# A change to a kernel

A Trainium2 kernel in Tile. Each change is traced through the code before it is run; then its result is given, and at the end why.

## The inputs

From the reference program:

~~~python
D_MODEL = 2048
BATCH = 1
SEQ = 256
DEPTH = 1
HG_HEADS = 16
HG_KDIM = 128
HG_VDIM = 128
HG_WIDTH = HG_HEADS * HG_KDIM
HG_CHUNK = 64
ATTN_GROUPS = ((128, 1), (512, 4), (2048, 16))
ATTN_HEADS_PER_GROUP = 4
HEAD_DIM = 128
ATTN_WIDTH = len(ATTN_GROUPS) * ATTN_HEADS_PER_GROUP * HEAD_DIM
ATTN_OUT = ATTN_HEADS_PER_GROUP * HEAD_DIM
ROPE_THETA = 10000.0
D_FF = 5632
CONV_WIDTH = 3
NORM_EPS = 1e-6
NEG_INF = -1e30
IN_COLS = 4 * HG_WIDTH + 3 * ATTN_WIDTH + 2 * D_MODEL
kernel_name = "hybrid_hgrn2_dilated_attn_convffn"
_drawn_inputs = setup_inputs
def setup_inputs(seed: int = 0) -> dict:
    key = jax.random.key(seed)
    ks = jax.random.split(key, 14)
    nrm = jax.random.normal
    f32 = jnp.float32
    return {
        'x': nrm(ks[0], (BATCH, SEQ, D_MODEL), f32),
        'norm1_g': 1.0 + 0.02 * nrm(ks[1], (DEPTH, D_MODEL), f32),
        'w_in': nrm(ks[2], (DEPTH, D_MODEL, IN_COLS), f32) * D_MODEL ** -0.5,
        'hg_lb_param': 0.5 * nrm(ks[3], (DEPTH + 1, HG_WIDTH), f32),
        'hg_norm_g': 1.0 + 0.02 * nrm(ks[4], (DEPTH, HG_VDIM), f32),
        'w_proj_a': nrm(ks[5], (DEPTH, HG_WIDTH, D_MODEL), f32) * HG_WIDTH ** -0.5,
        'w_proj_b': nrm(ks[6], (DEPTH, ATTN_OUT, D_MODEL), f32) * ATTN_OUT ** -0.5,
        'w_out': nrm(ks[7], (DEPTH, D_MODEL, D_MODEL), f32) * D_MODEL ** -0.5,
        'norm2_g': 1.0 + 0.02 * nrm(ks[8], (DEPTH, D_MODEL), f32),
        'w_up': nrm(ks[9], (DEPTH, D_MODEL, 2 * D_FF), f32) * D_MODEL ** -0.5,
        'conv_w': nrm(ks[10], (DEPTH, CONV_WIDTH, 2 * D_FF), f32) * CONV_WIDTH ** -0.5,
        'conv_b': 0.01 * nrm(ks[11], (DEPTH, 2 * D_FF), f32),
        'w_down': nrm(ks[12], (DEPTH, D_FF, D_MODEL), f32) * D_FF ** -0.5,
        'norm_f_g': 1.0 + 0.02 * nrm(ks[13], (D_MODEL,), f32),
    }
def setup_inputs(seed=0):
    import zlib
    import numpy as np
    out = dict(_drawn_inputs(seed))
    spreads = {}
    factors = {'norm1_g': 4.896,
     'hg_lb_param': 2.831,
     'hg_norm_g': 7.983,
     'norm2_g': 15.652,
     'conv_b': 30.554,
     'norm_f_g': 7.728}
    for name, (base, spread) in spreads.items():
        noise = np.random.default_rng([zlib.crc32(name.encode()), seed]).standard_normal(out[name].shape)
        drawn = base * np.exp(spread * noise) if base else spread * noise
        out[name] = __import__('jax').numpy.asarray(drawn.astype(out[name].dtype))
    for name, factor in factors.items():
        out[name] = (out[name] * factor).astype(out[name].dtype)
    return out
~~~

## The kernel

This version passes the check below. Parts that the changes do not touch are left out, as marked.

~~~python
import math
from collections import deque
from contextlib import ExitStack, contextmanager
import numpy as np
import concourse.bass as bass
import concourse.tile as tile
from concourse import mybir
from concourse._compat import with_exitstack
F32 = mybir.dt.float32
F32R = mybir.dt.float32r
U8 = mybir.dt.uint8
AF = mybir.ActivationFunctionType
ALU = mybir.AluOpType
AX = mybir.AxisListType
P = 128
T = 256
D = 2048
KD = D // P
NJ = D // 512
NH = 16
HG = 4
NGRP = NH // HG
C = HG * T
AG = 3
AH = 4
DFF = 5632
NFF = DFF // P
FB = 4
NBLK = NFF // FB
DOWN = {b: [(j, b - 2 - (b + 1) % 2, b - (b + 1) % 2) for j in ((0, 1) if b % 2 else (2, 3))] for b in range(3, NBLK)}
DOWN[1] = [(0, 0, 1), (1, 0, 1)]
DOWN[2] = [(2, 0, 1), (3, 0, 1)]
DOWN[NBLK - 1] += [(j, NBLK - 2, NBLK - 1) for j in range(NJ)]
UP_PAIRS = "SSPSSPSP"
EPS = 1e-6
UNIT = 16
HIDDEN_WAIT = 2
STAGES = 8
LOOKAHEAD = 2
SIDE_US = 1.8
ALIGN = 8
WARM = 12
START_X = {0: ((2, 4),), 1: ((4, 8),), 2: ((8, 12),), 3: ((12, 16),)}
def up_modes(b):
    return {0: "PPPSSPSP", 1: "SPPSSPSP", 2: "SPPSSPSP"}.get(b, UP_PAIRS)
BOTH = (0, 1)
def up_order(b):
    return {0: (0, 1, 2, 5, 3, 7, 4, 6), 1: (1, 0, 2, 3, 5, 4, 6, 7), 2: (1, 0, 2, 3, 5, 4, 6, 7)}.get(b, tuple(range(KD // 2)))
def stream_spec():
    spec, modes = [], {}
    def stat(name, col, k0, nk):
        for k in range(k0, k0 + nk):
            spec.append((name, k * P, col))
    def mov(name, col, k0, nk):
        for k in range(k0, k0 + nk):
            for c in range(4):
                spec.append((name, k * P, col + c * P))
    def pairs(name, n1, n2, k0, modes_of, order):
        for i in order:
            mode = modes_of[i]
            assert len(spec) % UNIT == 0
            k2, k1 = k0 + 2 * i, k0 + 2 * i + 1
            modes[len(spec) // UNIT] = mode
            blocks = [(k1, n1), (k2, n1), (k2, n2), (k1, n2)] if mode == "S" else [(k1, n1), (k2, n1), (k1, n2), (k2, n2)]
            for k, n in blocks:
                for c in range(4):
                    spec.append((name, k * P, n + c * P))
    o_q, o_f, o_i, o_g = 0, 2048, 4096, 6144
    o_aq, o_ak, o_av, o_ga, o_gb = 8192, 9728, 11264, 12800, 14848
    for k in range(KD):
        for base in (o_av, o_aq):
            for c in range(AH):
                spec.append(("w_in", k * P, base + c * P))
    for h in range(AH):
        stat("w_in", o_ak + h * P, 0, KD)
    for j in range(1, AG):
        for base in (o_aq, o_ak):
            for h in range(AH):
                stat("w_in", base + (j * AH + h) * P, 0, KD)
        mov("w_in", o_av + j * 512, 0, KD)
    for g in range(NGRP):
        for base in (o_f, o_q):
            for h in range(HG):
                stat("w_in", base + (g * HG + h) * P, 0, KD)
        mov("w_in", o_i + g * 512, 0, KD)
        mov("w_in", o_g + g * 512, 0, KD)
    for base in (o_ga, o_gb):
        for j in range(NJ):
            mov("w_in", base + j * 512, 0, KD)
    for j in range(NJ):
        mov("w_proj_b", j * 512, 0, AH)
        mov("w_proj_a", j * 512, 0, KD)
    for j in range(NJ):
        mov("w_out", j * 512, 0, KD)
    for b in range(NBLK):
        pairs("w_up", b * 512, DFF + b * 512, 0, up_modes(b), up_order(b))
        for j, b0, b1 in DOWN.get(b, ()):
            mov("w_down", j * 512, b0 * FB, (b1 - b0) * FB)
    for j in range(NJ):
        mov("w_down", j * 512, (NBLK - 1) * FB, FB)
    assert len(spec) % UNIT == 0
    return spec, modes
NUNITS = len(stream_spec()[0]) // UNIT
MODES = stream_spec()[1]
ADDS = sum(mode == "S" for mode in MODES.values())
ADD_FROM, ADD_SPAN = 44, 120
ORDER = np.concatenate([np.arange(P), np.arange(T - 1, P - 1, -1)])
def block_mask(b):
    p = np.arange(P)[:, None]
    m = np.repeat(np.arange(2), P // 2)[None, :]
    n = np.tile(np.repeat(np.arange(P // (2 * b)), b), 2)[None, :]
    return ((p // (2 * b) == n) & ((p // b) % 2 == m)).astype(np.float32)
LEVELS = (1, 2, 4, 8, 16, 32, 64)
def constants():
    half = P // 2
    inv = np.exp(np.float32(-math.log(10000.0)) * np.arange(half, dtype=np.float32) * np.float32(2.0 / P))
    ang = np.arange(T, dtype=np.float32)[:, None] * inv.astype(np.float32)[None, :]
    cos, sin = np.cos(ang).T, np.sin(ang).T
    rope = np.stack([np.concatenate([cos, cos], 0), np.concatenate([-sin, sin], 0)], 1).astype(np.float32)
    t, s = ORDER[:, None], ORDER[None, :]
    am = []
    for window, dil in ((128, 1), (512, 4), (2048, 16)):
        ok = (t >= s) & ((t - s) % dil == 0) & ((t - s) // dil <= window // dil)
        am.append(np.where(ok, 0.0, -1e30).astype(np.float32))
    levels = [block_mask(b) for b in LEVELS]
    return {
# ... lines 127 to 131 left out
PARAMS = [
    ("g2", KD), ("lb0", NH), ("lb1", NH), ("hn", 1),
    ("cw0", 2 * NFF), ("cw1", 2 * NFF), ("cw2", 2 * NFF), ("cb", 2 * NFF),
]
POFF = {}
# ... lines 137 to 140 left out
NPAR = _o
@with_exitstack
def hybrid_block(ctx, tc, x_p, x_t, weights, g1, gf, params, c_rope, c_mask0, c_mask1, c_level, out):
    nc = tc.nc
    vec, act, pe = nc.vector, nc.scalar, nc.tensor
    const = ctx.enter_context(tc.tile_pool(name="const", bufs=1))
    smp = ctx.enter_context(tc.tile_pool(name="smp", bufs=1))
    align = ctx.enter_context(tc.tile_pool(name="align", bufs=1))
    nc.gpsimd.memset(align.tile([P, ALIGN], F32, name="align"), 0.0)
    wp = ctx.enter_context(tc.tile_pool(name="wp", bufs=1))
    sb = ctx.enter_context(tc.tile_pool(name="sb", bufs=1))
    early = ExitStack()
    sbe = early.enter_context(tc.tile_pool(name="sbe", bufs=1))
    ps8 = ctx.enter_context(tc.tile_pool(name="ps8", bufs=1, space=bass.MemoryType.PSUM))
    turn = [0, 0]
    def w4(shape, name, dt=F32):
        return sb.tile([P] + list(shape), dt, tag="w4", name=name, bufs=18)
    def stage(name):
        return late["stage"].tile([P, 512], F32, tag="o2", name=name, bufs=6 if "pool" in late else STAGES - 2)
    def w1(name, n=T, dt=F32):
        return sbe.tile([P, n], dt, tag="w1", name=name, bufs=8)
    def e4(shape, name):
        return sbe.tile([P] + list(shape), F32, tag="e4", name=name, bufs=4)
    def small(shape, name, tag, bufs=2):
        return smp.tile([P] + list(shape), F32, tag=tag, name=name, bufs=bufs)
    def bank(i, name):
        return ps8.tile([P, 512], F32, tag=f"b{i}", name=name)
    def main_bank(name):
        turn[0] += 1
        return bank((turn[0] - 1) % 4, name)
    def side_bank(name):
        turn[1] += 1
        return bank(4 + (turn[1] - 1) % 4, name)
    g1s = const.tile([P, KD], F32, name="g1s")
    ones = const.tile([P, P], F32, name="ones")
    nc.gpsimd.memset(ones, 1.0)
    eps = const.tile([P, 1], F32, name="eps")
    nc.gpsimd.memset(eps, EPS)
    c15 = const.tile([P, 1], F32, name="c15")
    nc.gpsimd.memset(c15, 1.5)
    par = const.tile([P, NPAR], F32, name="par")
    rope = const.tile([P, 2, T], F32, name="rope")
    ident = const.tile([P, P], F32, name="ident")
    def pc(name, i=0):
        return par[:, POFF[name][0] + i : POFF[name][0] + i + 1]
    raws, splits, late = {}, {}, {}
    dram = ctx.enter_context(tc.tile_pool(name="dram", bufs=1, space=bass.MemoryType.DRAM))
    loaded, ready, to_add = [], {}, deque(sorted(u for u, mode in MODES.items() if mode == "S"))
    def add_blocks():
        if not to_add:
            return
        u = to_add.popleft()
        ready[u] = q = dram.tile([P, 512], F32, tag=f"q1_{u}", name=f"q1_{u}")
        b = [weights[u, :, i * 512 : (i + 1) * 512] for i in range(4)]
        with in_turn(loaded[-1]):
            nc.sync.dma_start(q, b[3])
        nc.gpsimd.dma_start(q, b[0], accum_op=ALU.add)
    ring = [0]
    last = [None, None]
    @contextmanager
    def in_turn(*instructions):
        with ExitStack() as stack:
            for i in instructions:
                stack.enter_context(tc.issue_after(i.ins))
            yield
    act.activation(small([1], "early", "tab", 1), eps, AF.Copy)
    xt = [w4([4, T], f"xt{q}") for q in range(4)]
    def load_x(k0, k1):
        for q in range(k0 // 4, (k1 - 1) // 4 + 1):
            a, b = max(k0, 4 * q), min(k1, 4 * q + 4)
            nc.sync.dma_start(xt[q][:, a - 4 * q : b - 4 * q, :], x_p[:, a:b, :])
    def load(u):
        if u >= NUNITS or u in raws:
            return
        r = wp.tile([P, UNIT * P], F32, tag="raw", name=f"raw{u}", bufs=3)
        n = (4, 2)[u] if u < 2 else 1
        w = UNIT * P // n
        if MODES.get(u) == "S":
            nc.sync.dma_start(r[:, : 3 * 512], weights[u, :, : 3 * 512])
            nc.sync.dma_start(r[:, 3 * 512 :], ready[u])
            n = 0
        for q in range(n):
            l = (nc.sync if u or q else act).dma_start(r[:, q * w : (q + 1) * w], weights[u, :, q * w : (q + 1) * w])
        if n:
            loaded.append(l)
        raws[u] = r
        for k0, k1 in START_X.get(u, ()):
            load_x(k0, k1)
        if u == 3:
            nc.sync.dma_start(ident, c_level[:, len(LEVELS) * P :])
            nc.sync.dma_start(rope, c_rope)
            nc.sync.dma_start(par, params)
    xu = [sbe.tile([P, 2, 2, T], F32R, tag="xu", name=f"xu{i}", bufs=KD // 2) for i in range(KD // 2)]
    def x_pair(k):
        return xu[k // 2][:, k % 2].rearrange("p a t -> p (a t)")
    def split_x(k):
        src, dst, g = xt[k // 4][:, k % 4], xu[k // 2][:, k % 2], g1s[:, k : k + 1]
        act.activation(dst[:, 0], src, AF.Copy, scale=g)
        vec.scalar_tensor_tensor(dst[:, 1], src, g, dst[:, 0].bitcast(F32), op0=ALU.mult, op1=ALU.subtract)
    def two_parts(hi, lo, src):
        act.activation(hi, src, AF.Copy)
        vec.tensor_tensor(lo, src, hi.bitcast(F32), op=ALU.subtract)
    def pair_tile(name):
        more = late.get("pool")
        n = ring[0] % (6 if more else 4)
        ring[0] = (n + 1) if more else (n + 1) % 4
        pool, bufs = (wp, 4) if n < 4 else (more, 2)
        return pool.tile([P, 2, 1024], F32R, tag="pair", name=name, bufs=bufs)
    def split_s(u):
        r = raws[u].rearrange("p (b n) -> p b n", b=4)
        pool = late["pool"]
        def parts(name, src):
            t = pair_tile(name)
            hi, lo = t[:, 0].rearrange("p (b n) -> p b n", b=2), t[:, 1].rearrange("p (b n) -> p b n", b=2)
            two_parts(hi, lo, src)
            return [(hi[:, i], lo[:, i]) for i in range(2)]
        b11, b21 = parts(f"sa{u}", r[:, 0:2])
        q2 = pool.tile([P, 512], F32, tag="q", name=f"q{u}", bufs=1)
        vec.tensor_tensor(q2, r[:, 2], r[:, 3], op=ALU.add)
        b22, q1 = parts(f"se{u}", r[:, 2:4])
        vec.tensor_tensor(r[:, 0], q2, r[:, 0], op=ALU.subtract)
        vec.tensor_tensor(r[:, 1], q2, r[:, 1], op=ALU.add)
        q3, q4 = parts(f"sf{u}", r[:, 0:2])
        g = pool.tile([P, 2, 512], F32R, tag="sg", name=f"sg{u}", bufs=1)
        two_parts(g[:, 0], g[:, 1], q2)
        splits[u] = {"11": b11, "21": b21, "22": b22, "q3": q3, "q1": q1, "q4": q4, "q2": (g[:, 0], g[:, 1])}
    def split(u):
        if u >= NUNITS or u in splits:
            return
        load(u)
        if MODES.get(u) == "S":
            split_s(u)
            return
        parts = []
        half = UNIT * P // 2
        for s in range(2):
            if u == NUNITS - NJ:
                hi, lo = w4([half], f"hi{u}_{s}", F32R), w4([half], f"lo{u}_{s}", F32R)
            else:
                t = pair_tile(f"hl{u}_{s}")
                hi, lo = t[:, 0], t[:, 1]
            n = 2 if u == 0 else 1
            w = half // n
            for q in range(n):
                raw = raws[u][:, s * half + q * w : s * half + (q + 1) * w]
                if u < KD // 2 and q == 0:
                    split_x(2 * u + s)
                last[0] = act.activation(hi[:, q * w : (q + 1) * w], raw, AF.Copy)
                last[1] = vec.tensor_tensor(lo[:, q * w : (q + 1) * w], raw, hi[:, q * w : (q + 1) * w].bitcast(F32), op=ALU.subtract)
            parts.append((hi, lo))
        splits[u] = parts
    ones_r = const.tile([P, P], F32R, name="ones_r")
    vec.tensor_copy(ones_r, ones)
    warm = side_bank("warm")
    for _ in range(WARM):
        pe.matmul(warm[:, :P], ones, ones, start=True, stop=True)
    pos = [0]
    side = deque()
    debt = [0.0]
    def pump(us):
        debt[0] += us
        while side and debt[0] > 0:
            try:
                debt[0] -= next(side[0])
            except StopIteration:
                side.popleft()
        if not side:
            debt[0] = min(debt[0], 0.0)
    def drain():
        while side:
            for _ in side[0]:
                pass
            side.popleft()
        debt[0] = 0.0
    def begin_unit(u):
        for v in range(u, u + LOOKAHEAD + 1):
            split(v)
        load(u + LOOKAHEAD + 1)
        pump(SIDE_US)
        if u >= ADD_FROM and (u - ADD_FROM) * ADDS // ADD_SPAN < ADDS:
            while len(to_add) > ADDS - 1 - (u - ADD_FROM) * ADDS // ADD_SPAN:
                add_blocks()
    def next_pair():
        u = pos[0] // UNIT
        begin_unit(u)
        pos[0] += UNIT
        if MODES[u] == "S":
            return splits[u]
        (h0, l0), (h1, l1) = splits[u]
        return {
            n: (h[:, i * 512 : (i + 1) * 512], l[:, i * 512 : (i + 1) * 512])
            for n, h, l, i in (("11", h0, l0, 0), ("21", h0, l0, 1), ("12", h1, l1, 0), ("22", h1, l1, 1))
        }
    def next_tiles(n):
        i = pos[0]
        u, r = divmod(i, UNIT)
        if r == 0:
            begin_unit(u)
        h, q = divmod(r, UNIT // 2)
        hi, lo = splits[u][h]
        pos[0] += n
        return hi[:, q * P : (q + n) * P], lo[:, q * P : (q + n) * P]
    def tile_step(ps, pairs, k, nk):
        hi, lo = next_tiles(1)
        pair = pairs(k)
        pe.matmul(ps, hi, pair, start=(k == 0), stop=False, skip_group_check=True)
        pe.matmul(ps[:, T:], lo, pair[:, :T], start=False, stop=(k == nk - 1), skip_group_check=True)
    def stationary(pairs, nk, name):
        ps = main_bank(name)
        for k in range(nk):
            tile_step(ps, pairs, k, nk)
        return ps
    def summed(ps, dst, name):
        t = w1(name)
        act.activation(t, ps[:, T:], AF.Copy)
        vec.tensor_tensor(dst, ps[:, :T], t, op=ALU.add)
    def split_pair(dst, src):
        act.activation(dst[:, 0], src, AF.Copy)
        vec.tensor_tensor(dst[:, 1], src, dst[:, 0].bitcast(F32), op=ALU.subtract)
    def newton_rsqrt(r, v, s):
        act.activation(s, v, AF.Sqrt)
        vec.reciprocal(r, s)
        vec.tensor_tensor(s, r, r, op=ALU.mult)
        vec.scalar_tensor_tensor(s, v, -0.5, s, op0=ALU.mult, op1=ALU.mult)
        vec.scalar_tensor_tensor(r, s, 1.5, r, op0=ALU.add, op1=ALU.mult)
    def rsqrt_rows(ssq, n, r, name):
        ps = side_bank(f"{name}_ps")
        pe.matmul(ps[:, :T], ones, ssq, start=True, stop=True)
        v = w1(f"{name}_v")
        vec.tensor_scalar(v, ps[:, :T], 1.0 / n, EPS, op0=ALU.mult, op1=ALU.add)
        newton_rsqrt(r, v, w1(f"{name}_s"))
    ssq = w1("ssq1")
    rst = const.tile([P, 2], F32, name="rst")
    rstd = const.tile([P, T], F32, name="rstd1")
    def first_norm():
        for q in range(4):
            sq = w4([4, T], f"sq{q}")
            act.activation(sq, xt[q], AF.Square)
            r = w1("ssqp", T) if q else ssq
            vec.tensor_reduce(r, sq.rearrange("p k t -> p t k"), axis=AX.X, op=ALU.add)
            if q:
                vec.tensor_tensor(ssq, ssq, r, op=ALU.add)
            yield 1.7
        rsqrt_rows(ssq, D, rstd, "rstd1")
# ... lines 385 to 390 left out
        for m in range(2):
            vec.tensor_copy(rst[:, m : m + 1], ps[:, m * P : m * P + 1])
        with in_turn(*last):
            lower_bounds()
        yield 2.0
    lbm = const.tile([P, NH], F32, name="lbm")
    lbe = const.tile([P, 2, NH], F32, name="lbe")
    lb = const.tile([P, 2, NH], F32, name="lb")
    def lower_bounds():
        l0 = par[:, POFF["lb0"][0] : POFF["lb0"][0] + NH]
        l1 = par[:, POFF["lb1"][0] : POFF["lb1"][0] + NH]
        vec.tensor_tensor(lbm, l0, l1, op=ALU.max)
        vec.tensor_tensor(lbe[:, 0], l0, lbm, op=ALU.subtract)
        vec.tensor_tensor(lbe[:, 1], l1, lbm, op=ALU.subtract)
        act.activation(lbe, lbe, AF.Exp)
        vec.tensor_tensor(lbm, lbe[:, 0], lbe[:, 1], op=ALU.add)
        vec.reciprocal(lbm, lbm)
        vec.tensor_tensor(lb[:, 0], lbe[:, 0], lbm, op=ALU.mult)
        vec.tensor_scalar(lb[:, 1], lb[:, 0], -1.0, 1.0, op0=ALU.mult, op1=ALU.add)
    side.append(first_norm())
    def moving_step(pst, parts, k, k0, nk):
        hi, lo = next_tiles(4)
        for m in range(2):
            xh, xl = parts(k, m)
            pe.matmul(pst[m], xl, hi, start=(k == k0), stop=False)
            pe.matmul(pst[m], xh, hi, start=False, stop=False)
            pe.matmul(pst[m], xh, lo, start=False, stop=(k == k0 + nk - 1))
    def moving(parts, k0, nk, name, pst=None):
        pst = pst or [main_bank(f"{name}_{m}") for m in range(2)]
        for k in range(k0, k0 + nk):
            moving_step(pst, parts, k, k0, nk)
        return pst
    PRODUCTS = {
        "S": ((1, "a11", "11"), (2, "a12", "21"), (5, "x1", "q1"), (3, "x4", "22"), (7, "x3", "q3"), (4, "a22", "q4"), (6, "x2", "q2")),
        "P": (
            (2, "a11", "11"), (2, "a12", "21"), (4, "a21", "11"), (4, "a22", "21"),
            (5, "a21", "12"), (5, "a22", "22"), (3, "d1", "12"), (3, "d2", "22"),
        ),
    }
    def operands(a, mode, i, name):
        f = a.rearrange("p k m t -> p (k m) t")
        if mode == "S":
            x = stage(f"{name}x32_{i}").rearrange("p (b t) -> p b t", b=4)
            vec.tensor_tensor(x[:, 0:2], f[:, 3:4].to_broadcast([P, 2, P]), f[:, 1:3], op=ALU.subtract)
            vec.tensor_tensor(x[:, 2], f[:, 2], x[:, 0], op=ALU.subtract)
            vec.tensor_tensor(x[:, 3], f[:, 0], x[:, 2], op=ALU.subtract)
            own = late["hv"].tile([P, 2, 3, P], F32R, tag=f"{name}s", name=f"{name}s{i}", bufs=sum(m == "S" for m in UP_PAIRS))
            parts = own, w4([2, 4, P], f"{name}x{i}", F32R)
            two_parts(parts[0][:, 0], parts[0][:, 1], f[:, 0:3])
            two_parts(parts[1][:, 0], parts[1][:, 1], x)
            names = ("a12", "a22", "a11"), ("x1", "x3", "x2", "x4")
            if i in BOTH:
                d = stage(f"{name}d32_{i}")[:, : 3 * P].rearrange("p (k t) -> p k t", k=3)
                vec.tensor_tensor(d[:, :2], a[:, :, 0], a[:, :, 1], op=ALU.subtract)
                vec.tensor_copy(d[:, 2], f[:, 3])
                parts += (w4([2, 3, P], f"{name}b{i}", F32R),)
                two_parts(parts[2][:, 0], parts[2][:, 1], d)
                names += (("d2", "d1", "a21"),)
        else:
            d = stage(f"{name}d32_{i}")[:, :T].rearrange("p (k t) -> p k t", k=2)
            vec.tensor_tensor(d, a[:, :, 0], a[:, :, 1], op=ALU.subtract)
            parts = w4([2, 4, P], f"{name}a{i}", F32R), late["hv"].tile([P, 2, 2, P], F32R, tag=f"{name}d", name=f"{name}d{i}", bufs=sum(m != "S" for m in UP_PAIRS))
            two_parts(parts[0][:, 0], parts[0][:, 1], f)
            two_parts(parts[1][:, 0], parts[1][:, 1], d)
            names = ("a12", "a22", "a11", "a21"), ("d2", "d1")
        return {n: (t[:, 0, j], t[:, 1, j]) for t, ns in zip(parts, names) for j, n in enumerate(ns)}
    def sevenfold(ops, modes_of, order, name):
        sums = {i: late_bank(i, f"{name}_{i}") for i in range(1, 8)}
        left = {i: sum(p[0] == i for mode in modes_of for p in PRODUCTS[mode]) for i in sums}
        fresh = set(sums)
        for i in order:
# ... lines 462 to 470 left out
    def unfold(p, r, neg, name):
        r0, r1 = r[:, 0:1], r[:, 1:2]
        t, v = stage(f"{name}t"), stage(f"{name}v")
        act.activation(t, p[1], AF.Copy)
        vec.tensor_tensor(v, p[6], t, op=ALU.subtract)
        c11, c21, c12, c22 = (
            late["stage"].tile([P, 512], F32, tag="c", name=f"{name}c{n}", bufs=4) for n in ("11", "21", "12", "22")
# ... lines 478 to 480 left out
        act.activation(c12, v, AF.Copy, scale=r0)
        vec.scalar_tensor_tensor(c21, p[7], neg, c21, op0=ALU.mult, op1=ALU.add)
        vec.scalar_tensor_tensor(c11, p[2], r0, c11, op0=ALU.mult, op1=ALU.add)
        vec.scalar_tensor_tensor(c22, p[5], r1, c21, op0=ALU.mult, op1=ALU.subtract)
        vec.scalar_tensor_tensor(c12, p[5], r0, c12, op0=ALU.mult, op1=ALU.add)
        vec.scalar_tensor_tensor(c21, p[4], r1, c21, op0=ALU.mult, op1=ALU.add)
        vec.scalar_tensor_tensor(c12, p[3], r0, c12, op0=ALU.mult, op1=ALU.add)
        return c11, c21, c12, c22
    def x_parts(k, m):
        pair = x_pair(k)
        return pair[:, m * P : (m + 1) * P], pair[:, T + m * P : T + (m + 1) * P]
    def normed(pst, dst):
        for m in range(2):
            act.activation(dst[:, m], pst[m], AF.Copy, scale=rst[:, m : m + 1])
    def sig(pst, dst):
        for m in range(2):
            act.activation(dst[:, m], pst[m], AF.Sigmoid, scale=rst[:, m : m + 1])
    aq, ak, av = [], [], []
    def rope_side(raw, dst, name):
        xs = w4([AH, T], f"xs_{name}")
        nc.gpsimd.dma_start(xs[0:64], raw[64:128])
        nc.gpsimd.dma_start(xs[64:128], raw[0:64])
        cosr = rope[:, 0:1].to_broadcast([P, AH, T])
        sinr = rope[:, 1:2].to_broadcast([P, AH, T])
        vec.tensor_tensor(dst, raw, cosr, op=ALU.mult)
        yield 1.2
        vec.tensor_tensor(xs, xs, sinr, op=ALU.mult)
        yield 1.2
        vec.tensor_tensor(dst, dst, xs, op=ALU.add)
        yield 1.2
    def attention_in(j, nm, banks=None):
        raw = w4([AH, T], f"a{nm}raw{j}")
        for h in range(AH):
            ps = banks[h] if banks else stationary(x_pair, KD, f"a{nm}{j}_{h}")
            summed(ps, raw[:, h], f"a{nm}t{j}_{h}")
        dst = w4([AH, T], f"a{nm}{j}")
        side.append(rope_side(raw, dst, f"{nm}{j}"))
        return dst
    v0 = w4([2, 512], "av0")
    vps = [main_bank(f"avp0_{m}") for m in range(2)]
    qps = [(main_bank if h < 2 else side_bank)(f"aqp0_{h}") for h in range(AH)]
    with tc.manual_schedule(engines={mybir.EngineType.Activation, mybir.EngineType.DVE, mybir.EngineType.SP}):
        nc.sync.dma_start(g1s, g1)
        load_x(0, 2)
        for k in range(KD):
            moving_step(vps, x_parts, k, 0, KD)
            for h in range(AH):
                tile_step(qps[h], x_pair, k, KD)
        drain()
    normed(vps, v0)
    aq.append(attention_in(0, "q", qps))
    ak.append(attention_in(0, "k"))
    av.append(v0)
    for j in range(1, AG):
        aq.append(attention_in(j, "q"))
        ak.append(attention_in(j, "k"))
        v = w4([2, 512], f"av{j}")
        normed(moving(x_parts, 0, KD, f"avp{j}"), v)
        av.append(v)
    mask0, mask1 = w4([AG, P], "mask0"), w4([AG, T], "mask1")
    nc.gpsimd.dma_start(mask0, c_mask0)
    nc.gpsimd.dma_start(mask1, c_mask1)
    ob = [w4([2, 2, T], f"ob{i}", F32R) for i in range(2)]
    scale = float(P) ** -0.5
    def attention_side():
        for h in range(AH):
            pts = []
            for m in range(2):
                w = P * (m + 1)
                sm = w4([AG * w], f"sm{h}_{m}")
                banks = [(0, 3)] if m == 0 else [(0, 2), (2, 3)]
                for lo_j, hi_j in banks:
                    ps = side_bank(f"sc{h}_{m}_{lo_j}")
# ... lines 554 to 595 left out
    NL = len(LEVELS)
# ... lines 597 to 604 left out
    def pick(t, offset, *dims):
        a = t[:]
        return bass.AP(tensor=a.tensor, offset=a.offset + offset, ap=[list(a.ap[0])] + [list(d) for d in dims])
    M = HG * P
    def earlier(t, b):
        return pick(t, 0, (M + b, 2), (2 * b, M // (2 * b)), (1, b))
    def later(t, b):
        return pick(t, b, (M - b, 2), (2 * b, M // (2 * b)), (1, b))
    def hgrn_side(g, f, k, q, gt, v):
        qp = w4([2, HG, P], f"qp{g}")
        vec.tensor_tensor(qp, q, k, op=ALU.mult)
# ... lines 616 to 629 left out
        vec.tensor_tensor(qp, q, f, op=ALU.mult)
        yield 1.2
        tot, nt = f, 2 * M
        for li, b in enumerate(LEVELS):
            ps = side_bank(f"lv{g}_{b}")
            psv = ps.rearrange("p (m h t) -> p m h t", m=2, h=HG)
            ks = sbe.tile([P, M], F32, tag="o2", name=f"ks{g}_{b}", bufs=5)
# ... lines 637 to 658 left out
            if b < 64:
                new = sbe.tile([P, half], F32, tag=f"tot{b}", name=f"tot{g}_{b}", bufs=1)
# ... lines 661 to 666 left out
        a01 = sbe.tile([P, HG, P], F32, tag="a01", name=f"a01_{g}", bufs=1)
        act.activation(a01.rearrange("p h t -> p (h t)"), ps, AF.Copy)
        yield 0.1
        for m in range(2):
# ... lines 671 to 676 left out
            sq = sbe.tile([P, M], F32, tag="o2", name=f"osq{g}_{m}", bufs=5)
# ... lines 678 to 684 left out
            o1 = sbe.tile([P, HG, P], F32, tag="o2", name=f"oo{g}_{m}", bufs=5)
# ... lines 686 to 701 left out
    def halves(a):
        return a.rearrange("p (m t) -> p m t", m=2)
# ... lines 704 to 717 left out
        vec.tensor_tensor(t, t, r, op=ALU.mult)
        return t
    def silu(t, name):
        s = w4(list(t.shape[1:]), name)
        act.activation(s, t, AF.Sigmoid)
        vec.tensor_tensor(t, t, s, op=ALU.mult)
# ... lines 724 to 737 left out
        pst = moving(x_parts, 0, KD, f"gp{g}")
# ... lines 739 to 743 left out
    for n in range(2):
        for j in range(NJ):
            t = w4([2, 512], f"eg{n}_{j}")
            sig(moving(x_parts, 0, KD, f"egp{n}_{j}"), t)
            eg.append(t)
    drain()
    early.close()
    late["hv"] = ctx.enter_context(tc.tile_pool(name="sbh", bufs=1))
    mid = ExitStack()
    sbm = mid.enter_context(tc.tile_pool(name="sbm", bufs=1))
    late["stage"] = sbm
    def ob_parts(k, m):
        pair = ob[k // 2][:, k % 2].rearrange("p a t -> p (a t)")
        return pair[:, m * P : (m + 1) * P], pair[:, T + m * P : T + (m + 1) * P]
    def ot_parts(k, m):
        og = ot[k // HG, m]
        return og[:, k % HG, 0], og[:, k % HG, 1]
    mixed = [[sbm.tile([P, 4, 2, P], F32R, tag="mix", name=f"mix{j}_{m}", bufs=2 * NJ) for m in range(2)] for j in range(NJ)]
    def mix_parts(k, m):
        t = mixed[k // 4][m]
        return t[:, k % 4, 0], t[:, k % 4, 1]
    for j in range(NJ):
        psb = moving(ob_parts, 0, AH, f"yb{j}")
        ybs = []
        for m in range(2):
            yb = stage(f"ybs{j}_{m}")
            vec.tensor_tensor(yb, psb[m], eg[NJ + j][:, m], op=ALU.mult)
            ybs.append(yb)
        psa = moving(ot_parts, 0, KD, f"ya{j}")
        for m in range(2):
            ya = stage(f"yas{j}_{m}")
            vec.tensor_tensor(ya, psa[m], eg[j][:, m], op=ALU.mult)
            vec.tensor_tensor(ya, ya, ybs[m], op=ALU.add)
            pt = side_bank(f"mixt{j}_{m}")
            for c in range(4):
                pe.transpose(pt[:, c * P : (c + 1) * P], ya[:, c * P : (c + 1) * P], ident)
            pt = pt.rearrange("p (c t) -> p c t", c=4)
            hi, lo = (
                pick(mixed[j][m], a * P + (P - 1 if m else 0), (2 * P, 4), (-1 if m else 1, P)) for a in range(2)
            )
            act.activation(hi, pt, AF.Copy)
            vec.tensor_tensor(lo, pt, hi.bitcast(F32), op=ALU.subtract)
    ht = []
    for j in range(NJ):
        t = w4([2, 512], f"h{j}")
        act.dma_start(t, x_t[:, j])
        ht.append(t)
    hv = []
    def square_sums(name):
        return const.tile([P, 2, NJ], F32, name=name)
    def square_sum(dst, j, m, name):
        act.activation(stage(name), ht[j][:, m], AF.Square, accum_out=dst[:, m, j : j + 1])
    def rsqrt_tokens(sums, name):
        v, r, s = (const.tile([P, 2], F32, name=f"{name}_{n}") for n in "vrs")
        vec.tensor_reduce(v, sums, axis=AX.X, op=ALU.add)
        vec.tensor_scalar(v, v, 1.0 / D, EPS, op0=ALU.mult, op1=ALU.add)
        newton_rsqrt(r, v, s)
        return r, s
    ss2 = square_sums("ss2")
    for j in range(NJ):
        pst = moving(mix_parts, 0, KD, f"wo{j}")
        h = ht[j]
        for m in range(2):
            vec.tensor_tensor(h[:, m], h[:, m], pst[m], op=ALU.add)
        for i in range(2):
            pt = side_bank(f"ht{j}_{i}").rearrange("p (c t) -> p c t", c=2)
            for c in range(2):
                for m in range(2):
                    n = (2 * i + c) * P
                    pe.transpose(pt[:, c, m * P : (m + 1) * P], h[:, m, n : n + P], ident)
            a = stage(f"hg{j}_{i}").rearrange("p (c t) -> p c t", c=2)
            for c in range(2):
                act.activation(a[:, c], pt[:, c], AF.Copy, scale=pc("g2", 4 * j + 2 * i + c))
            hv.append(operands(a.rearrange("p c (m t) -> p c m t", m=2), UP_PAIRS[len(hv)], len(hv), "hv"))
        for m in range(2):
            square_sum(ss2, j, m, f"sq2_{j}_{m}")
# ... lines 820 to 823 left out
    place = {2: 0, 4: 1, 5: 2, 3: 3, 1: 4, 7: 5, 6: 6, 8: 7}
    def late_bank(i, name):
        return bank(place[i], name)
    late["pool"] = late["stage"] = ctx.enter_context(tc.tile_pool(name="sbl", bufs=1))
    def convolve(ups, c0, t, name):
        for i in range(2):
            pt = late_bank(8, f"{name}t{i}").rearrange("p (c t) -> p c t", c=2)
            for c in range(2):
                for m in range(2):
                    n = (2 * i + c) * P
                    pe.transpose(pt[:, c, m * P : (m + 1) * P], ups[m][:, n : n + P], ident)
            taps = [stage(f"{name}e{n}{i}").rearrange("p (c t) -> p c t", c=2) for n in range(2)]
            d = t[:, 2 * i : 2 * i + 2]
            for c in range(2):
# ... lines 838 to 841 left out
            for n, e in enumerate(taps):
                vec.tensor_tensor(d[:, :, 2 - n :], d[:, :, 2 - n :], e[:, :, : T - 2 + n], op=ALU.add)
            yield SIDE_US
    ff = {}
    def hidden_side(b, sums):
        c11, c21, c12, c22 = unfold(sums, rstd2, neg2, f"up{b}")
        for _ in range(HIDDEN_WAIT):
            yield SIDE_US
        a, g = (late["pool"].tile([P, FB, T], F32, tag="uc", name=f"u{n}{b}", bufs=2) for n in "ab")
        yield from convolve((c11, c21), b * FB, a, f"ua{b}")
        gelu = act.activation(a, a, AF.Gelu_apprx_tanh)
        if b == NBLK - 1:
            with in_turn(gelu):
                act.activation(small([1], "tab", "tab", 1), eps, AF.Sqrt)
        yield from convolve((c12, c22), NFF + b * FB, g, f"ub{b}")
        vec.tensor_tensor(g, a, g, op=ALU.mult)
        ff[b] = [w4([2, 2, T], f"ff{b}_{i}", F32R) for i in range(2)]
        for i in range(2):
            d, s = ff[b][i], g[:, 2 * i : 2 * i + 2]
            two_parts(d[:, :, 0], d[:, :, 1], s)
    def ff_parts(k, m):
        t = ff[k // FB][k % FB // 2][:, k % 2]
        return t[:, 0, m * P : (m + 1) * P], t[:, 1, m * P : (m + 1) * P]
    for b in range(NBLK):
        sums = sevenfold(hv, up_modes(b), up_order(b), f"up{b}")
        drain()
        side.append(hidden_side(b, sums))
        pump(0.0001)
        for j, b0, b1 in DOWN.get(b, ()):
            pst = moving(ff_parts, b0 * FB, (b1 - b0) * FB, f"dn{b}_{j}", [late_bank(i, f"dn{b}_{j}_{i}") for i in ((4, 6) if j % 2 else (1, 5))])
            for m in range(2):
                if b == NBLK - 1:
                    vec.tensor_tensor(ht[j][:, m], ht[j][:, m], pst[m], op=ALU.add)
                else:
                    t = stage(f"dns{b}_{j}_{m}")
                    act.activation(t, pst[m], AF.Copy)
                    nc.gpsimd.dma_start(ht[j][:, m], t, accum_op=ALU.add)
    drain()
    gfb = [w4([2, 512], f"gfb{i}") for i in range(2)]
    for i in range(2):
        nc.gpsimd.dma_start(gfb[i].rearrange("p a n -> p (a n)"), gf[:, i * 1024 : (i + 1) * 1024].to_broadcast([P, 1024]))
    ss3 = square_sums("ss3")
    v3, r3, s3 = (const.tile([P, 2], F32, name=f"rstd3_{n}") for n in "vrs")
    first = NUNITS - NJ
    for m in range(2):
        mc = slice(m, m + 1)
        for j in range(NJ):
            if not m:
                begin_unit(first + j)
            ps = late_bank((7, 6, 8, 2)[j] if m else (1, 5, 4, 3)[j], f"last{m}_{j}")
            for k in range(FB):
                xh, xl = ff_parts((NBLK - 1) * FB + k, m)
                hi, lo = (t[:, k % 2 * 512 : (k % 2 + 1) * 512] for t in splits[first + j][k // 2])
                pe.matmul(ps, xl, hi, start=(k == 0), stop=False)
                pe.matmul(ps, xh, hi, start=False, stop=False)
                pe.matmul(ps, xh, lo, start=False, stop=(k == FB - 1))
            h = ht[j][:, m]
            vec.tensor_tensor(h, h, ps, op=ALU.add)
            square_sum(ss3, j, m, f"sq3_{j}_{m}")
            if j < NJ - 1:
                vec.tensor_tensor(h, h, gfb[j // 2][:, j % 2], op=ALU.mult)
        v, r, t = v3[:, mc], r3[:, mc], s3[:, mc]
        vec.tensor_reduce(v, ss3[:, m], axis=AX.X, op=ALU.add)
        vec.tensor_scalar(v, v, 1.0 / D, EPS, op0=ALU.mult, op1=ALU.add)
        newton_rsqrt(r, v, t)
        for j in range(NJ):
# ... lines 908 to 910 left out
            elif j == 1:
                act.activation(h, h, AF.Copy, scale=r)
            else:
                vec.tensor_scalar(h, h, r, None, op0=ALU.mult)
            (act if j % 2 else nc.sync).dma_start(out[:, j, m], h)
def kernel(**inputs):
    import concourse.bacc as _bacc
    from concourse.bass_utils import run_bass_kernel_spmd as _run
    a = {k: np.asarray(v) for k, v in inputs.items()}
    mats = {n: a[n][0] for n in ("w_in", "w_proj_a", "w_proj_b", "w_out", "w_up", "w_down")}
    spec, _ = stream_spec()
# ... lines 922 to 924 left out
    def cols(v):
        return np.asarray(v).reshape(-1, P).T
    par = np.empty((P, NPAR), np.float32)
    values = {
        "g2": cols(a["norm2_g"][0]),
        "lb0": cols(a["hg_lb_param"][0]), "lb1": cols(a["hg_lb_param"][1]), "hn": cols(a["hg_norm_g"][0]),
        "cw0": cols(a["conv_w"][0, 0]), "cw1": cols(a["conv_w"][0, 1]), "cw2": cols(a["conv_w"][0, 2]),
        "cb": cols(a["conv_b"][0]),
    }
    for n, (o, wd) in POFF.items():
        par[:, o : o + wd] = values[n]
    def tokens_last(x):
        return np.ascontiguousarray(x.T.reshape(KD, P, T).transpose(1, 0, 2))
    arrays = {
        "x_p": tokens_last(a["x"][0][ORDER]),
        "x_t": np.ascontiguousarray(a["x"][0].reshape(2, P, NJ, 512).transpose(1, 2, 0, 3)),
        "weights": w.reshape(NUNITS, P, UNIT * P),
        "g1": cols(a["norm1_g"][0]),
        "gf": np.ascontiguousarray(a["norm_f_g"][None]),
# ... lines 944 to 947 left out
    args = [nc.dram_tensor(n, v.shape, mybir.dt.from_np(v.dtype), kind="ExternalInput").ap() for n, v in arrays.items()]
    args.append(nc.dram_tensor("y", (P, NJ, 2, 512), F32, kind="ExternalOutput").ap())
    with tile.TileContext(nc) as tc:
        hybrid_block(tc, *args)
    r = _run(nc, [arrays], core_ids=[0])
# ... lines 953 to 955 left out
~~~

## The check

Each version is built for the chip and then run in the instruction-level simulator with its race detector on. The run must end, and the outputs must be finite and agree with the reference within bounds. A version can fail by a data race, a semaphore race, a deadlock, NaN or inf, wrong values, a read of memory that it has not written, or a refusal by the build. The simulator fills memory that was never written with NaN and refuses most reads of bytes that still belong to an earlier tile. Tile gives a tile its slot at its first write; tiles of one tag take their slots in the order in which the code first writes them, while other ready work may be reordered; a deadlock over slots is found when the kernel is built.

## Change 1, to the kernel above

~~~diff
--- before.py
+++ after.py
@@ -31,7 +31,7 @@
 DOWN[1] = [(0, 0, 1), (1, 0, 1)]
 DOWN[2] = [(2, 0, 1), (3, 0, 1)]
 DOWN[NBLK - 1] += [(j, NBLK - 2, NBLK - 1) for j in range(NJ)]
-UP_PAIRS = "SSPSSPSP"
+UP_PAIRS = "SSSPSSSP"
 EPS = 1e-6
 UNIT = 16
 HIDDEN_WAIT = 2
@@ -42,10 +42,10 @@
 WARM = 12
 START_X = {0: ((2, 4),), 1: ((4, 8),), 2: ((8, 12),), 3: ((12, 16),)}
 def up_modes(b):
-    return {0: "PPPSSPSP", 1: "SPPSSPSP", 2: "SPPSSPSP"}.get(b, UP_PAIRS)
+    return "PPSPSSSP" if b < 3 else UP_PAIRS
 BOTH = (0, 1)
 def up_order(b):
-    return {0: (0, 1, 2, 5, 3, 7, 4, 6), 1: (1, 0, 2, 3, 5, 4, 6, 7), 2: (1, 0, 2, 3, 5, 4, 6, 7)}.get(b, tuple(range(KD // 2)))
+    return {0: (0, 1, 3, 2, 4, 5, 7, 6), 1: (0, 2, 1, 4, 3, 5, 6, 7), 2: (0, 2, 1, 4, 3, 5, 6, 7)}.get(b, tuple(range(KD // 2)))
 def stream_spec():
     spec, modes = [], {}
     def stat(name, col, k0, nk):
@@ -102,8 +102,13 @@
     return spec, modes
 NUNITS = len(stream_spec()[0]) // UNIT
 MODES = stream_spec()[1]
-ADDS = sum(mode == "S" for mode in MODES.values())
-ADD_FROM, ADD_SPAN = 44, 120
+DRAM_SUMS = sorted(u for u, mode in MODES.items() if mode == "S")
+ADD_FROM, ADD_TO, ADD_LATE = 44, 166, 8
+def additions(u):
+    n = len(DRAM_SUMS) + 3
+    if u <= ADD_TO:
+        return max(0, (u - ADD_FROM) * (n - 12) // (ADD_TO - ADD_FROM))
+    return min(n, n - 12 + (u - ADD_TO) // ADD_LATE)
 ORDER = np.concatenate([np.arange(P), np.arange(T - 1, P - 1, -1)])
 def block_mask(b):
     p = np.arange(P)[:, None]
@@ -156,7 +161,7 @@
     def w4(shape, name, dt=F32):
         return sb.tile([P] + list(shape), dt, tag="w4", name=name, bufs=18)
     def stage(name):
-        return late["stage"].tile([P, 512], F32, tag="o2", name=name, bufs=6 if "pool" in late else STAGES - 2)
+        return late["stage"].tile([P, 512], F32, tag="o2", name=name, bufs=5 if "pool" in late else STAGES - 2)
     def w1(name, n=T, dt=F32):
         return sbe.tile([P, n], dt, tag="w1", name=name, bufs=8)
     def e4(shape, name):
@@ -183,19 +188,21 @@
     ident = const.tile([P, P], F32, name="ident")
     def pc(name, i=0):
         return par[:, POFF[name][0] + i : POFF[name][0] + i + 1]
-    raws, splits, late = {}, {}, {}
+    raws, splits, loaded_q, late = {}, {}, {}, {}
     dram = ctx.enter_context(tc.tile_pool(name="dram", bufs=1, space=bass.MemoryType.DRAM))
-    loaded, ready, to_add = [], {}, deque(sorted(u for u, mode in MODES.items() if mode == "S"))
+    loaded, ready, to_add, to_copy = [], {}, deque(DRAM_SUMS), deque()
     def add_blocks():
-        if not to_add:
-            return
-        u = to_add.popleft()
-        ready[u] = q = dram.tile([P, 512], F32, tag=f"q1_{u}", name=f"q1_{u}")
-        b = [weights[u, :, i * 512 : (i + 1) * 512] for i in range(4)]
-        with in_turn(loaded[-1]):
-            nc.sync.dma_start(q, b[3])
-        nc.gpsimd.dma_start(q, b[0], accum_op=ALU.add)
-    ring = [0]
+        turns = [to_copy.popleft()] if len(to_copy) > (2 if to_add else 0) else []
+        if to_add:
+            u = to_add.popleft()
+            ready[u] = [dram.tile([P, 512], F32, tag=f"q{i}_{u}", name=f"q{i}_{u}") for i in (1, 2)]
+            turns.append((u, ready[u][0], weights[u, :, 3 * 512 :], 0))
+            to_copy.append((u, ready[u][1], ready[u][0], 2))
+        for u, q, src, i in turns:
+            with in_turn(loaded[-1]):
+                nc.sync.dma_start(q, src)
+            nc.gpsimd.dma_start(q, weights[u, :, i * 512 : (i + 1) * 512], accum_op=ALU.add)
+    ring, added = [0], [0]
     last = [None, None]
     @contextmanager
     def in_turn(*instructions):
@@ -215,9 +222,11 @@
         r = wp.tile([P, UNIT * P], F32, tag="raw", name=f"raw{u}", bufs=3)
         n = (4, 2)[u] if u < 2 else 1
         w = UNIT * P // n
-        if MODES.get(u) == "S":
+        if u in DRAM_SUMS:
             nc.sync.dma_start(r[:, : 3 * 512], weights[u, :, : 3 * 512])
-            nc.sync.dma_start(r[:, 3 * 512 :], ready[u])
+            nc.sync.dma_start(r[:, 3 * 512 :], ready[u][0])
+            loaded_q[u] = late["pool"].tile([P, 512], F32, tag="q", name=f"q{u}", bufs=2)
+            nc.sync.dma_start(loaded_q[u], ready[u][1])
             n = 0
         for q in range(n):
             l = (nc.sync if u or q else act).dma_start(r[:, q * w : (q + 1) * w], weights[u, :, q * w : (q + 1) * w])
@@ -254,15 +263,14 @@
             hi, lo = t[:, 0].rearrange("p (b n) -> p b n", b=2), t[:, 1].rearrange("p (b n) -> p b n", b=2)
             two_parts(hi, lo, src)
             return [(hi[:, i], lo[:, i]) for i in range(2)]
+        q2 = loaded_q[u]
+        g = pool.tile([P, 2, 512], F32R, tag="sg", name=f"sg{u}", bufs=1)
+        two_parts(g[:, 0], g[:, 1], q2)
         b11, b21 = parts(f"sa{u}", r[:, 0:2])
-        q2 = pool.tile([P, 512], F32, tag="q", name=f"q{u}", bufs=1)
-        vec.tensor_tensor(q2, r[:, 2], r[:, 3], op=ALU.add)
         b22, q1 = parts(f"se{u}", r[:, 2:4])
         vec.tensor_tensor(r[:, 0], q2, r[:, 0], op=ALU.subtract)
         vec.tensor_tensor(r[:, 1], q2, r[:, 1], op=ALU.add)
         q3, q4 = parts(f"sf{u}", r[:, 0:2])
-        g = pool.tile([P, 2, 512], F32R, tag="sg", name=f"sg{u}", bufs=1)
-        two_parts(g[:, 0], g[:, 1], q2)
         splits[u] = {"11": b11, "21": b21, "22": b22, "q3": q3, "q1": q1, "q4": q4, "q2": (g[:, 0], g[:, 1])}
     def split(u):
         if u >= NUNITS or u in splits:
@@ -317,9 +325,9 @@
             split(v)
         load(u + LOOKAHEAD + 1)
         pump(SIDE_US)
-        if u >= ADD_FROM and (u - ADD_FROM) * ADDS // ADD_SPAN < ADDS:
-            while len(to_add) > ADDS - 1 - (u - ADD_FROM) * ADDS // ADD_SPAN:
-                add_blocks()
+        while added[0] < additions(u):
+            add_blocks()
+            added[0] += 1
     def next_pair():
         u = pos[0] // UNIT
         begin_unit(u)
@@ -421,7 +429,7 @@
             moving_step(pst, parts, k, k0, nk)
         return pst
     PRODUCTS = {
-        "S": ((1, "a11", "11"), (2, "a12", "21"), (5, "x1", "q1"), (3, "x4", "22"), (7, "x3", "q3"), (4, "a22", "q4"), (6, "x2", "q2")),
+        "S": ((6, "x2", "q2"), (1, "a11", "11"), (2, "a12", "21"), (5, "x1", "q1"), (3, "x4", "22"), (7, "x3", "q3"), (4, "a22", "q4")),
         "P": (
             (2, "a11", "11"), (2, "a12", "21"), (4, "a21", "11"), (4, "a22", "21"),
             (5, "a21", "12"), (5, "a22", "22"), (3, "d1", "12"), (3, "d2", "22"),
@@ -868,7 +876,7 @@
         side.append(hidden_side(b, sums))
         pump(0.0001)
         for j, b0, b1 in DOWN.get(b, ()):
-            pst = moving(ff_parts, b0 * FB, (b1 - b0) * FB, f"dn{b}_{j}", [late_bank(i, f"dn{b}_{j}_{i}") for i in ((4, 6) if j % 2 else (1, 5))])
+            pst = moving(ff_parts, b0 * FB, (b1 - b0) * FB, f"dn{b}_{j}", [late_bank(i, f"dn{b}_{j}_{i}") for i in ((4, 7) if j % 2 else (1, 5))])
             for m in range(2):
                 if b == NBLK - 1:
                     vec.tensor_tensor(ht[j][:, m], ht[j][:, m], pst[m], op=ALU.add)
~~~

### Trace

1. Hunks in diff order.
 - `UP_PAIRS` becomes "SSSPSSSP": six S, two P. This moves the tags `hvs` and `hvd` and, from block 3 on, the modes at i = 2, 3 and 5.
 - `up_modes` and `up_order` are new for blocks 0 to 2.
 - `ADDS`/`ADD_SPAN` give way to `DRAM_SUMS` and `additions(u)`.
 - `stage` in the late pool drops from 6 to 5 slots.
 - `add_blocks` makes two DRAM tiles per S unit, q1 and q2. `added` counts calls.
 - `load` fetches q2 into an SBUF tile, tag "q", bufs 2.
 - `split_s` takes `q2 = loaded_q[u]`, drops the VectorE add and writes `sg` first.
 - `begin_unit` drives `add_blocks` from `additions`.
 - The S product list starts with `(6, "x2", "q2")`.
 - Down projections with odd j use sums 4 and 7 instead of 4 and 6.

2. Operand names. Does every mode find its operands in `hv`? `operands` is called with `UP_PAIRS[i]`, so i = 3 and 7 build P parts and the rest build S parts. Blocks 0 to 2 use "PPSPSSSP", which differs from `UP_PAIRS` only at i = 0 and 1, both P there. `BOTH = (0, 1)` adds d2, d1 and a21 for those two, beside a12, a22, a11, x1 to x4. P needs a11, a12, a21, a22, d1, d2: all present. Each order in `up_order` is a permutation of 0 to 7. The `hvs` count is 6 and `hvd` is 2, equal to the tiles made. Each i still takes one w4 tile, plus one for `BOTH`, ten as before.

3. Unit numbers. The w_in attention part is 8+4+2·12 = 36 units, the HGRN groups 64 (to 100), gates 32 (132), projections 20 (152), w_out 16 (168). Up blocks start at 168, 176, 186, 196, then every 12: 208, 220, 232, 244, 256, 268, 280. With the last down units and four final ones, NUNITS is 300.

4. First S load: does `late["pool"]` exist by then? `load` now needs it, one unit earlier than `split_s` does. Block 0 in order (0,1,3,2,4,5,7,6) has modes P, P, P, S, S, S, P, S, so the S units are 171, 172, 173, 175. `begin_unit(167)` reaches at most `load(170)`, a P unit. Unit 171 is loaded by `begin_unit(168)`, inside the first `sevenfold`, after `late["pool"] = late["stage"] = ...`. That line closes it.

5. DRAM sums, timing. S units number 3·4 + 8·6 = 60, so n = 63. Calls are numbered from 0.
 - Calls 0, 1, 2 make q1 of items 0, 1, 2, and `to_copy` reaches length 3.
 - Call 3 finds 3 > 2, takes the q2 copy of item 0, then makes q1 of item 3. So q2 of item i comes with call i+3.
 - Calls 60, 61, 62 see an empty `to_add`, threshold 0, and pop items 57, 58, 59.

 `additions(166)` is 122·51//122 = 51 calls, so q2 exists through item 47. Item 48 is unit 268, needs 52 calls, reached at u = 174; its load is at 265. Item 54 (unit 280) needs 58 calls, u = 222; its load is at 277. Item 59 (unit 286) needs 63, u = 262; its load is at 283. Every `ready[u][1]` is thus both created and filled in code order before its load.

6. DRAM sums, values and order. The unit's blocks for S are k1n1, k2n1, k2n2, k1n2. q1 = block 3 + block 0, as before. q2 is a copy of q1 plus block 2, by `i = 2`; the removed line was `r[:, 2] + r[:, 3]` with r[:, 3] holding q1, the same sum. The Trainium skill warns that two DMAs through one engine are not ordered and that an accumulating DMA beside another access of the same bytes loses writes. Here q1 and q2 are pool tiles: the q1 copy, its accumulate, the q2 copy that reads q1, the q2 accumulate and the final load all name them, so Tile places completion waits between each pair. Accumulation is issued from `nc.gpsimd`, the legal issuer. Each tag is unique per u.

7. `in_turn(loaded[-1])` on the sync copies: could it form a cycle? `loaded` holds only non-S loads, at most u+3. The copies of that moment feed units far ahead (step 5), or, at the narrowest, item 59, 21 units ahead. The ordered-after load does not need them. No cycle arises.

8. Slots of "q", bufs 2. At `begin_unit(u)` the load of u+3 takes the slot of an S unit at least two S units earlier, at latest u+1. That slot is released after `split_s(u+1)` has read it in `two_parts` and the two `tensor_tensor` lines. That split waits for pair slots and for `sg`, which unit u's matmuls release. Unit u's own raw, q and pairs were issued earlier on every queue, so the sync queue standing on q(u+3) holds up only later loads and sums. The chain ends at matmuls that are ready.

9. `sg`, bufs 1, now first written at the head of `split_s`. sg(u+2) waits for the q2 matmuls of u+1. Does that hold back something those need? Pairs of u+1 are written by earlier code; if pairs of u+2 wait, they wait on unit u. The boundary trip: `begin_unit(195)` splits 197, whose `sg` waits on unit 196's product 6, which needs sum 6's bank. That bank is released by `unfold`, emitted by `pump(0.0001)` before the down units. The remaining convolution work is ready and can be reordered past the waiting write. With q2 first in "S", `sg` also falls free earlier in each unit.

10. In-place writes. `r[:, 0]` and `r[:, 1]` are overwritten after `parts("sa")` reads them; `r[:, 2:4]` is read by `se` unaltered. q3 = q2 − b11 and q4 = q2 + b21 keep their formula. q2 itself is only read.

11. PSUM. Down tiles on sum 7 use bank 5, on sum 4 bank 1, on 1 and 5 banks 4 and 2. `unfold` reads p[7] and p[4], so these tiles wait for the unfold by tag, then are copied out before the next block's sums 7 and 4 start. Sum 6 keeps bank 6 free for the new first product. The start flags sit in omitted `sevenfold` lines; `fresh` is a set over sums, and the printed part does not depend on product order.

12. Space. Late pools in bytes: wp 3·8192 + 4·8192 = 57344; w4 18·4096 = 73728; hv 6·3072 + 2·2048 = 22528; sbl pair 16384, o2 10240, c 8192, q 4096, sg 4096, uc 8192 = 51200. Total 204800. Printed const tiles come to about 7000 (par 1604, rope 2048, rstd1 1024, three 512 tiles, the rest small). About 211900 against about 212800. Against the earlier version the growth is 1024: hv +1024, with q +2048 offset by o2 −2048. It fits on the printed tiles, with about 1 KiB left; some small tiles are in omitted lines. The mid phase holds 32768 + 12288 = 45056 in place of 51200, smaller.

13. Five stage slots: `unfold` holds two (its `t` is released by the first write of its `v`), `convolve` two, a down copy one, all but that `t` released by work not needing another stage. Progress stays possible.

14. Weighing: no fault found. The riskiest new access is the load of `ready[u][1]` into "q"; it is closed by `additions` leading each load (step 5) and by Tile's tracking of the DRAM tile. The remaining doubt is the tight SBUF total and slot order. The forecast is that the version passes.

Verdict before the run: it passes the check (chance of passing: 83 in 100).

### Result

The version passed the check. It also gave the right result on a Trainium2 chip.

## Why change 1 passed

A near version produced NaN or inf:

~~~text
NonfiniteError: q2_286_11672 has 65536 nan elements, 100%
~~~

From that version to this one:

~~~diff
--- before.py
+++ after.py
@@ -106,5 +106,5 @@
 ADD_FROM, ADD_TO, ADD_LATE = 44, 166, 8
 def additions(u):
-    n = len(DRAM_SUMS) + 2
+    n = len(DRAM_SUMS) + 3
     if u <= ADD_TO:
         return max(0, (u - ADD_FROM) * (n - 12) // (ADD_TO - ADD_FROM))
~~~

The easiest place to break is the call count. One `add_blocks` call makes q1 of an item, but q2 trails by three calls, since `len(to_copy) > (2 if to_add else 0)` lets the first copy go only at call 3 (from 0). There are 60 S units, so calls 0 to 59 make every q1 and q2 of items 0 to 56. Calls 60, 61 and 62 must make q2 of items 57, 58 and 59. `n = len(DRAM_SUMS) + 3` gives 63 calls. The last is reached at unit 262, before `begin_unit(283)` loads unit 286.

With `+ 2` there are 62 calls, 0 to 61, and item 59, unit 286, stays in `to_copy`. Its tile `q2_286` was created at call 59 but never filled. The message names that tile, with 65536 = 128·512 elements, 100% NaN: nothing wrote any of it. The read was likely `nc.sync.dma_start(loaded_q[u], ready[u][1])`; the message does not name it. The rule comes from the code's counts; that unwritten memory holds NaN comes from the check's description and the message. What the near version does on a chip: not run.

The trace in hindsight. The forecast was right. Step 5 decided it: it ran calls 60, 61 and 62 by hand, popped items 57, 58 and 59 and found 63 calls due at u = 262 against a load at 283. The recount agrees, as do the unit starts in step 3 and the 204800 bytes in step 12. One slip: step 7, "item 59, 21 units ahead"; unit 286 is 24 ahead of 262, and only its load at 283 is 21 ahead. Step 11 leaned on omitted `sevenfold` lines, step 12 on omitted small tiles, and steps 9 and 13 on a guess about reordering and progress. The pass settles the space and slot doubts; the right result on the chip is reported as well.

To carry over. When a change delays one stage of a work queue by a fixed number of calls, count the total calls through the draining tail and check that the last item is filled before its load.
